# A change to a kernel

A Trainium2 kernel in raw Bass. Each change is traced through the code before it is run; then its result is given, and at the end why.

## The inputs

From the reference program:

~~~python
D_MODEL = 1024
BATCH = 1
SEQ = 512
DEPTH = 1
HEAD_DIM = 64
N_DIFF_HEADS = 4
DIFF_V_DIM = 2 * HEAD_DIM
N_SB_HEADS = 8
DIFF_QK_WIDTH = N_DIFF_HEADS * 2 * HEAD_DIM
DIFF_V_WIDTH = N_DIFF_HEADS * DIFF_V_DIM
SB_WIDTH = N_SB_HEADS * HEAD_DIM
MIX_WIDTH = DIFF_V_WIDTH + SB_WIDTH
QKV_WIDTH = 2 * DIFF_QK_WIDTH + DIFF_V_WIDTH + 3 * SB_WIDTH
QKV_SPLITS = (DIFF_QK_WIDTH, 2 * DIFF_QK_WIDTH, 2 * DIFF_QK_WIDTH + DIFF_V_WIDTH,
              2 * DIFF_QK_WIDTH + DIFF_V_WIDTH + SB_WIDTH,
              2 * DIFF_QK_WIDTH + DIFF_V_WIDTH + 2 * SB_WIDTH)
D_FF = 2816
CONV_WIDTH = 3
N_BUCKETS = 32
MAX_DISTANCE = 128
Q_BLOCK = 128
RMS_EPS = 1e-6
MIX_WIDTH_2 = D_MODEL
NSA_HEADS = MIX_WIDTH_2 // 2 // HEAD_DIM
NSA_KV_HEADS = 2
SWA_HEADS = MIX_WIDTH_2 // 2 // HEAD_DIM
SWA_KV_HEADS = 2
CMP_BLOCK = 32
CMP_STRIDE = 16
CMP_HIDDEN = 256
SEL_BLOCK = 64
SEL_TOPK = 16
SEL_Q_CHUNK = 64
NSA_WINDOW = 512
SWA_WINDOW = 128
BAND_BLOCK = 128
N_NSA_BRANCHES = 3
def setup_inputs(seed=0):
    out = dict(first_inputs(seed))
    for name, value in second_inputs(seed + 1).items():
        if name != "x":
            out[name + "_2"] = value
    return out
def setup_inputs(seed=0):
    import zlib
    import numpy as np
    out = dict(_drawn_inputs(seed))
    spreads = {}
    factors = {'lambda_q1': 3.721,
     'lambda_k1': 2.7,
     'lambda_q2': 64.0,
     'conv_b': 6.533,
     'cmp_k_pos_2': 27.021,
     'cmp_k_b1_2': 64.0,
     'cmp_v_b1_2': 21.551,
     'swa_sinks_2': 6.992}
    for name, (base, spread) in spreads.items():
        noise = np.random.default_rng([zlib.crc32(name.encode()), seed]).standard_normal(out[name].shape)
        drawn = base * np.exp(spread * noise) if base else spread * noise
        out[name] = jnp.asarray(drawn.astype(out[name].dtype))
    for name, factor in factors.items():
        out[name] = (out[name] * factor).astype(out[name].dtype)
    return out
~~~

## The kernel

This version passes the check below. Parts that the changes do not touch are left out, as marked.

~~~python
from contextlib import ExitStack
import math
import numpy as np
import concourse.bass as bass
from concourse import mybir
F32 = mybir.dt.float32
F32R = mybir.dt.float32r
I32 = mybir.dt.int32
ALU = mybir.AluOpType
ACT = mybir.ActivationFunctionType
AX_X = mybir.AxisListType.X
P = 128
T = 512
TB = T // P
D = 1024
KC = D // P
HD = 64
# ... lines 18 to 20 left out
RING = 6
AHEAD = RING - 1
DEEP = 4
# ... lines 24 to 30 left out
CMP_BLOCK, CMP_STRIDE, CMP_HID = 32, 16, 256
NCMP = (T - CMP_BLOCK) // CMP_STRIDE + 1
# ... lines 33 to 73 left out
            order += list(range(16, 20))
    order += [24 + j for j in WO_ORDER] + list(range(U_UP1, U_MIX))
    order += [U_MIX + MIX_AT[name] for name in MIX_FIRST]
    order += list(range(U_MIX + 13, U_MIX + 17))
    order += [U_MIX + (17 + CMP_AT[name] if name in CMP_AT else MIX_AT[name]) for name in FILL2_TASKS]
    return order + [U_WO2 + j for j in WO_ORDER] + list(range(U_UP3, N_UNITS))
MIX_AT = {n: i for i, n in enumerate(("q0", "q1", "q2", "q3", "ks", "kw", "kc", "vc",
                                      "qb0", "qb1", "qb2", "qb3", "kb"))}
CMP_AT = {f"{n}{t}": 4 * s + t for s, n in enumerate(("cmp_k", "cmp_v")) for t in range(4)}
MIX_FIRST = ["ks", "kw", "q0", "q1"]
FILL2_TASKS = (["kc", "vc", "q2"] + [f"cmp_k{t}" for t in range(4)] + ["q3"]
               + [f"cmp_v{t}" for t in range(4)] + ["kb", "qb0", "qb1", "qb2", "qb3"])
ORDER = unit_order()
def fill2_unit(name):
    return U_FILL2 + FILL2_TASKS.index(name)
def chunk_unit(ci):
    return (4 if ci < 4 else 8) + ci
CHUNK_BANK = [4, 5, 7, 6] + [7 - ci % 2 for ci in range(4, 16)]
EVAC2 = [n for n in MIX_FIRST + FILL2_TASKS if n in MIX_AT]
BANK2 = {"ks": 0, "kw": 1, "q0": 2, "q1": 3, "vc": 7}
NAT_BANK = [4, 5, 7, 2]
TURN_ORDER = [[c if kind == "diff" else 4 + c for kind, c in GROUPS1], [0, 1, 2, 3, 4, 6, 5, 7]]
FILL2 = [4] * 48 + [6] * 4 + [0] + [6] * 4 + [0] + [3] * 8 + [0] + [3] * 8 + [0] + [3] * 8
FILL2 = FILL2 + [(0, 4), 0] + [(0, 4), (3, 0)] * 5 + [(3, 12), (12, 6), 6]
def fill2_steps(name):
    return sum(12 if n in CMP_AT else 24 for n in FILL2_TASKS[:FILL2_TASKS.index(name) + 1])
def filled(table, count):
    total = 0
    for n, f in enumerate(table):
        total += sum(f) if isinstance(f, tuple) else f
        if total >= count:
            return n
    raise AssertionError(count)
FILL1 = ([7] * 8 + [8] * 4) * 2 + [7] * 8 + [6] * 4 + [5] * 4 + [4] * 3
FILL1 = FILL1 + [(0, 4)] * 2 + [(3, 4)] * 4 + [(3, 12), (12, 6)]
def turn_steps(g):
    return 4 * (g + 1) + 3 * max(0, g - 1)
NEXT_LATE = {14: 46, 15: 49}
def bucket_runs():
    exact = N_BUCKETS // 2
    runs = [(b, b, b) for b in range(exact)]
    d = np.arange(exact, T)
    large = exact + (np.log(d.astype(np.float32) / exact) / math.log(MAX_DISTANCE / exact)
                     * (N_BUCKETS - exact)).astype(np.int32)
    large = np.minimum(large, N_BUCKETS - 1)
    for b in range(exact, N_BUCKETS):
        at = d[large == b]
        if len(at):
            runs.append((b, int(at[0]), int(at[-1])))
    return runs
def build(nc, weights, x_t, params, rows, table_t, bias_line, out_t):
    with ExitStack() as top:
        def sem(name):
            return top.enter_context(nc.semaphore(name))
        def sb(name, shape, dtype=F32, ctx=top):
            return ctx.enter_context(nc.sbuf_tensor(name, shape, dtype))
        row = sb("row", [P, N_ROW])
        epsc = sb("epsc", [P, 1])
        rcol = sb("rcol", [P, TB])
        sb("gap0", [P, 8])
        w_hi = sb("w_hi", [P, RING, UNIT], F32R)
        with ExitStack() as scope:
            stage = sb("stage", [P, RING, UNIT], ctx=scope)
# ... lines 137 to 149 stand in the diff
        with ExitStack() as scope:
            Y2 = sb("Y2", [P, KC, T], ctx=scope)
        H_hi = sb("H_hi", [P, KC, T], F32R)
        H_lo = sb("H_lo", [P, KC, T], F32R)
        with ExitStack() as scope:
            A = sb("A", [P, FC, T], ctx=scope)
            A_hi = sb("A_hi", [P, DEEP, T], F32R, scope)
            A_lo = sb("A_lo", [P, DEEP, T], F32R, scope)
            conv = sb("conv", [P, 2, 2, T], ctx=scope)
        with ExitStack() as scope:
            with ExitStack() as inner:
                kp_hi_flat = sb("kp_hi", [P, 2 * T], F32R, inner)
                kp_lo_flat = sb("kp_lo", [P, 2 * T], F32R, inner)
            L1 = sb("L1", [P, 2, T], ctx=scope)
            scratch = sb("scratch", [P, 2 * T], ctx=scope)
            with ExitStack() as inner:
                C = sb("C", [P, 8, T], ctx=inner)
            with ExitStack() as inner:
                K_f = sb("K_f", [P, 2, T], ctx=inner)
                QF = sb("QF", [P, 6, T], ctx=inner)
                B_f = sb("B_f", [P, T], ctx=inner)
                QB = sb("QB", [P, 4, T], ctx=inner)
            with ExitStack() as inner:
                T_hi = sb("T_hi", [P, KC, T], F32R, inner)
            QK = sb("QK", [P, 16, T], ctx=scope)
            V = sb("V", [P, 2, TB, T], ctx=scope)
            O = sb("O", [P, TB, D], ctx=scope)
            with ExitStack() as inner:
                T_lo = sb("T_lo", [P, KC, T], F32R, inner)
            strip = sb("strip", [P, 8, T], ctx=scope)
            L0 = sb("L0", [P, 2, T], ctx=scope)
            ident_r = sb("ident_r", [P, P], F32R, scope)
            mask_r = sb("mask_r", [P, P], F32R, scope)
            cdist = sb("cdist", [P, P], ctx=scope)
            kc2 = sb("kc2", [P, 64], ctx=scope)
            hid = sb("hid", [P, 2, 2, 2 * NCMP], ctx=scope)
        W, WT = sq, tmp
        line = O[0:N_DIFF, 0, 0:LINE]
        kpair = V[:, 1, 0:2, :]
        def as_windows(t):
            return t[:, 0:16 * 2 * NCMP].rearrange("p (j n) -> p j n", j=16)
        kp_hi, kp_lo = as_windows(kp_hi_flat), as_windows(kp_lo_flat)
        kp = as_windows(scratch)
        def LM(m, n):
            return (L0, L1)[m][:, n % 2, :]
        def hidden(s):
            return QF[0:2 * NCMP, 0, s * CMP_HID:(s + 1) * CMP_HID]
        HOME2 = {"ks": K_f[:, 0, :], "kw": K_f[:, 1, :], "kb": B_f[:, :], "kc": QF[:, 0, :], "vc": QF[:, 1, :]}
        for r in range(4):
            HOME2[f"q{r}"], HOME2[f"qb{r}"] = QF[:, 2 + r, :], QB[:, r, :]
        vc4 = QF[:, 0, :]
        def cmp_L(g):
            return L1[:, g, :]
        def cmp_PT(h):
            return scratch[:, bass.ts(h, P)]
        def swa_strip(h):
            home = V[:, 1, h // 2, :]
            return home[:, (h % 2) * 256:(h % 2 + 1) * 256]
        PS = top.enter_context(nc.psum_tensor("PS", [P, 8, T], F32))
        def pc(name, k, n=1):
            a, _ = PARAMS[name]
            return par[:, a + k:a + k + n]
        loaded = [sem(f"loaded{i}") for i in range(RING)]
        hi_done = sem("hi_done")
        lo_done = sem("lo_done")
        unit_done = sem("unit_done")
        x_loaded = [sem(f"x_loaded{i}") for i in range(4)]
# ... lines 217 to 222 stand in the diff
        out_done = sem("out_done")
        block = top.enter_context(nc.Block())
        y_done = [sem(f"y_done{i}") for i in range(3)]
        unit_end = {}
        _ended = 0
        for _u in range(N_UNITS):
            _last = [(U_DN1, 0), (U_DN2, 1), (U_DN3, 2)]
            _of = [i for d, i in _last if d + FC - 2 <= _u < d + FC]
            if _of:
                unit_end[_u] = (y_done[_of[0]], KC)
            else:
                _ended += 1
                unit_end[_u] = (unit_done, _ended)
        def wait_unit(eng, u):
            done, count = unit_end[u]
            eng.wait_ge(done, count)
        norm_summed = sem("norm_summed")
        norm_log = sem("norm_log")
        norm_inverse = sem("norm_inverse")
        STAT = 6
        norms = []
        class Norm:
            def __init__(self, name, at, kind, src, before=None, stay=(), order=range(KC)):
                self.name, self.at, self.src, self.before, self.stay, self.order = name, at, src, before, stay, order
                self.total = rstd[:, :] if before is None else conv[:, 0, 0, :]
                if before is None and at > 1:
                    self.ready = sem(f"{name}_ready")
                self.fold = kind == "fold"
                self.adds = KC - 1 if self.fold else KC - 3 if kind == "final" else KC - 2
                self.banks = (2, 4) if kind == "final" else (STAT, 2)
                self.passed = 1 if self.fold else 2
                for other in norms:
                    self.passed += other.passes
# ... lines 256 to 261 stand in the diff
                    self.done = sem(f"{name}_done")
                else:
                    self.scaled = sem(f"{name}_scaled")
                if kind == "post":
                    self.x_done = sem(f"{name}_x_done")
            def wait_ready(self, eng, k):
                if self.at == 1:
                    eng.wait_ge(x_loaded[k // 2] if k else x0_loaded, 16)
                elif self.before is None:
                    eng.wait_ge(self.ready, k + 1)
                else:
                    eng.wait_ge(self.before.x_done, k + 1)
            def place(self, k):
                return PS[:, k, :] if k in self.stay else self.src[:, k, :]
        n_attn_pre = Norm("attn_pre", 1, "fold", X)
        n_attn_post = Norm("attn_post", 2, "post", QK, stay=(KC - 1,))
        n_ffn_pre = Norm("ffn_pre", 3, "fold", X, n_attn_post)
        n_ffn_post = Norm("ffn_post", 4, "post", Y2, stay=[k for k in range(KC) if k not in MOVED])
        n_ffn1 = Norm("ffn1", 5, "fold", X, n_ffn_post)
        n_mix = Norm("mix", 6, "fold", X)
        n_ffn2 = Norm("ffn2", 7, "fold", X, order=WO_ORDER)
        n_final = Norm("final", 8, "final", X)
        def halves():
            return [slice(0, T // 2), slice(T // 2, T)]
        def act_square(act, n, k, src):
            if k >= 2:
                act.wait_ge(n.added, max(1, k - 2))
            if n.fold or k < KC - 1:
                act.activation(sq[:, k % 2, :], src, ACT.Square).then_inc(n.squared, 1)
            else:
                for cols in halves():
                    act.activation(sq[:, k % 2, cols], src[:, cols], ACT.Square).then_inc(n.squared, 1)
        def dve_add(dve, n, k):
            dve.wait_ge(n.squared, k + 1)
            if k >= 2:
# ... lines 297 to 321 stand in the diff
                act.activation(rstd[:, cols], PS[:, n.banks[half], cols], ACT.Ln, bias=epsc[:, 0:1]).then_inc(norm_log, 1)
                act.wait_ge(norm_log, count)
                act.activation(rstd[:, cols], rstd[:, cols], ACT.Exp, scale=-0.5).then_inc(norm_inverse, 1)
        def act_fold(act, n, k):
            n.wait_ready(act, k)
            c = n.order[k]
            act.activation(H_hi[:, c, :], X[:, c, :], ACT.Copy, scale=pc(n.name, c)).then_inc(n.hi, 1)
        def act_norm(act, n):
            for k in range(KC):
                act_square(act, n, k, X[:, k, :])
            act_inverse(act, n)
        def dve_fold(dve, n, k):
            dve.wait_ge(n.hi, k + 1)
            c = n.order[k]
            dve.scalar_tensor_tensor(out=H_lo[:, c, :], in0=X[:, c, :], scalar=pc(n.name, c),
                                     in1=H_hi[:, c, :].bitcast(F32), op0=ALU.mult,
                                     op1=ALU.subtract).then_inc(n.done, 1)
# ... lines 339 to 344 stand in the diff
            for part in ([range(units - late), range(units - late, units)] if late else [range(units)]):
                pe.wait_ge(lo_done, u0 + part[-1] + 1)
                for k in range(KC):
                    pe.wait_ge(n.hi, k + 1)
                    c = n.order[k]
                    for j in part:
                        for w in (w_hi, w_lo):
                            pe.matmul(PS[:, j, :], w[:, (u0 + j) % RING, bass.ts(c, P)], H_hi[:, c, :],
                                      start=(k == 0 and w is w_hi), stop=False)
            for j in range(units):
                for k in range(KC):
                    if j == 0:
                        pe.wait_ge(n.done, k + 1)
                    c = n.order[k]
                    m = pe.matmul(PS[:, j, :], w_hi[:, (u0 + j) % RING, bass.ts(c, P)], H_lo[:, c, :],
                                  start=False, stop=(k == KC - 1))
                m.then_inc(unit_done, 1)
        def dve_post(dve, n):
            for half, cols in enumerate(halves()):
                dve.wait_ge(norm_inverse, n.passed - 1 + half)
                dve.scalar_tensor_tensor(out=tmp[:, 0, cols], in0=n.place(0)[:, cols], scalar=pc(n.name, 0),
                                         in1=rstd[:, cols], op0=ALU.mult, op1=ALU.mult).then_inc(n.scaled, 1)
                dve.wait_ge(n.scaled, half + 1)
                add = dve.tensor_tensor(X[:, 0, cols], X[:, 0, cols], tmp[:, 0, cols], ALU.add)
            add.then_inc(n.x_done, 1)
            for k in range(1, KC):
                if k >= 2:
                    dve.wait_ge(n.x_done, k - 1)
                dve.scalar_tensor_tensor(out=tmp[:, k % 2, :], in0=n.place(k), scalar=pc(n.name, k),
                                         in1=rstd[:, :], op0=ALU.mult, op1=ALU.mult).then_inc(n.scaled, 1)
                dve.wait_ge(n.scaled, k + 2)
                dve.tensor_tensor(X[:, k, :], X[:, k, :], tmp[:, k % 2, :], ALU.add).then_inc(n.x_done, 1)
        def split_matmul(pe, out, w_slot, w_cols, h_hi, h_lo, first, last, skip=False):
            a, b = w_hi[:, w_slot, w_cols], w_lo[:, w_slot, w_cols]
            pe.matmul(out, a, h_hi, start=first, stop=False, skip_group_check=skip)
            pe.matmul(out, a, h_lo, start=False, stop=False, skip_group_check=skip)
            return pe.matmul(out, b, h_hi, start=False, stop=last, skip_group_check=skip)
        def pe_chunk(pe, slot, bank, hi=H_hi, lo=H_lo):
            for k in range(KC):
                m = split_matmul(pe, PS[:, bank, :], slot, bass.ts(k, P), hi[:, k, :], lo[:, k, :],
                                 k == 0, k == KC - 1)
            m.then_inc(unit_done, 1)
        def pe_token_unit(pe, u, t, banks, width, free=None):
            for tb in range(TB):
                for kk in range(2):
                    k = 2 * t + kk
                    wh = w_hi[:, u % RING, kk * T:kk * T + width]
                    wl = w_lo[:, u % RING, kk * T:kk * T + width]
                    hh, hl = H_hi[:, k, bass.ts(tb, P)], H_lo[:, k, bass.ts(tb, P)]
                    o = PS[:, banks[tb], 0:width]
                    if free and kk == 0 and tb in free:
                        pe.wait_ge(*free[tb])
                    pe.matmul(o, hh, wh, start=(k == 0), stop=False)
                    pe.matmul(o, hh, wl, start=False, stop=False)
                    m = pe.matmul(o, hl, wh, start=False, stop=(k == KC - 1))
            m.then_inc(unit_done, 1)
        def act_hi(act, u):
            if u < N_UNITS:
                slot = u % RING
                act.wait_ge(loaded[slot], 16 * (u // RING + 1))
                act.activation(w_hi[:, slot, :], stage[:, slot, :], ACT.Copy).then_inc(hi_done, 1)
        def act_next(act, u):
            act_hi(act, u + AHEAD)
        def pool_lo(pool, u):
            slot = u % RING
            pool.wait_ge(hi_done, u + 1)
            for half in range(2):
                cols = bass.ts(half, T)
                lo = pool.tensor_tensor(w_lo[:, slot, cols], stage[:, slot, cols], w_hi[:, slot, cols].bitcast(F32),
                                        ALU.subtract)
# ... lines 415 to 425 left out
        def pe_ffn(pe, inst, u_up, u_dn, norm):
# ... lines 427 to 434 left out
            for f in range(FC - 2):
# ... lines 436 to 438 left out
                for at, m in enumerate(FIRST_ORDER if f == 0 else range(KC)):
                    if f == 0 and at in (2, 4, 6):
                        pe.wait_ge(zs, z0 + 2 * FC - 6 + at)
                    mm = split_matmul(pe, PS[:, m, :], slot, bass.ts(m, P), A_hi[:, f % DEEP, :], A_lo[:, f % DEEP, :],
                                      f == 0, False)
                mm.then_inc(unit_done, 1)
            pe.wait_ge(lo_done, u_dn + FC)
            for m in LAST_ORDER[inst]:
                for f in (FC - 2, FC - 1):
                    if m == LAST_ORDER[inst][0]:
                        pe.wait_ge(a_lo_done, inst * FC + f + 1)
                    mm = split_matmul(pe, PS[:, m, :], (u_dn + f) % RING, bass.ts(m, P), A_hi[:, f % DEEP, :],
                                      A_lo[:, f % DEEP, :], False, f == FC - 1)
                mm.then_inc(y_done[inst], 1)
        def act_ffn(act, inst, u_up, u_dn, convolved):
            g0 = inst * FC
            def split(f):
# ... lines 456 to 458 left out
                act.activation(A_hi[:, f % DEEP, :], A[:, f, :], ACT.Copy).then_inc(a_hi_done, 1)
# ... lines 460 to 492 left out
        def dve_strip(dve, h):
            dve.wait_ge(const_done, 16)
            dve.tensor_scalar(strip[:, h, :], L0[:, 1, :], slope(h), None, ALU.mult).then_inc(strips_done[1], 1)
        def dve_ffn(dve, inst, u_up, u_dn, convolved):
# ... lines 497 to 503 left out
            def split(f):
                dve.wait_ge(a_hi_done, g0 + f + 1)
                dve.tensor_tensor(A_lo[:, f % DEEP, :], A[:, f, :], A_hi[:, f % DEEP, :].bitcast(F32),
                                  ALU.subtract).then_inc(a_lo_done, 1)
# ... lines 508 to 605 left out
        for items in (items1, items2):
            pre, at = 0, 0
            for n, it in enumerate(items):
# ... lines 609 to 611 left out
                it.bank = [(it.map0 + m) % 3 for m in range(len(it.maps))]
# ... lines 613 to 632 left out
        T_PS, PV_PS = 3, 5
# ... lines 634 to 670 left out
        def pe_attn(pe, a, fill=None, per_item=()):
# ... lines 672 to 675 left out
            for n in range(len(items) + 3):
# ... lines 677 to 683 left out
                if it is not None and (it.kind == "diff" or n % 2 == 0):
# ... lines 685 to 688 left out
                    for cols in pieces(it.nk):
                        last = cols.stop == it.nk
                        for x, m in maps:
                            q, k = x.maps[m]
                            mm = pe.matmul(PS[:, x.bank[m], cols], q, k[:, cols], start=True,
                                           stop=(not last or x.kind != "sb"))
                            if last and (x.kind == "soft" or m == 1):
                                mm.then_inc(a.qk_done, 1)
                    if it.kind == "sb":
                        for x, m in maps:
                            pe.matmul(PS[:, x.bank[0], x.nk - P:x.nk], ident_r[:, :], mask_r[:, :],
                                      start=False, stop=True).then_inc(a.qk_done, 1)
                run_fill(early)
                if 2 <= n < len(items) + 2:
# ... lines 703 to 706 left out
                    for kb in range(it.nk // P):
                        mm = pe.transpose(PS[:, T_PS + it.n % 2, bass.ts(kb, P)], W[:, it.n % 2, bass.ts(kb, P)], ident[:, :])
                    mm.then_inc(a.turned, 1)
                run_fill(late)
                if n >= 3:
# ... lines 712 to 715 left out
                    for kb in range(it.nk // P):
                        mm = pe.matmul(PS[:, PV_PS, 0:it.dv], WT[:, it.n % 2, bass.ts(kb, P)], it.v[kb],
                                       start=(kb == 0), stop=(kb == it.nk // P - 1))
                    mm.then_inc(a.pv_done, 1)
                for what in a.hooks["pe"].get(n, []):
                    what(pe)
        def act_attn(act, a, link, after):
            items = a.items
            for n in range(len(items) + 2):
                for what in a.hooks["act0"].get(n, []):
                    what(act)
                if n < len(items) and items[n].kind == "sb":
# ... lines 728 to 734 left out
                    c = link(act.activation(z, PS[:, it.bank[0], 0:it.nk], ACT.Abs))
# ... lines 736 to 757 left out
                if n >= 2:
# ... lines 759 to 762 left out
                    act.activation(WT[:, it.n % 2, 0:it.nk], PS[:, T_PS + it.n % 2, 0:it.nk], ACT.Copy).then_inc(a.wt_ready, 1)
                for what in a.hooks["act"].get(n, []):
                    what(act)
        def dve_attn(dve, a, link, after):
            items = a.items
            for n in range(len(items) + 4):
# ... lines 769 to 782 left out
                if n < len(items):
# ... lines 784 to 790 left out
                    S = PS[:, it.bank[0], 0:it.nk]
                    if it.kind == "sb":
# ... lines 793 to 798 left out
                        dve.tensor_tensor(z, S, z, ALU.subtract).then_inc(a.s_read, 1)
                    else:
                        for m in range(len(it.maps)):
                            dve.tensor_tensor_reduce(
                                out=LM(m, n)[:, 0:it.nk], in0=PS[:, it.bank[m], 0:it.nk], in1=it.bias,
# ... lines 804 to 836 left out
        def pe_turn1(pe, b, g):
            k, bank = TURN_ORDER[b][g], 7
# ... lines 839 to 848 left out
            for i in range(TB):
                mm = pe.transpose(PS[:, bank, bass.ts(i, P)], O[:, i, bass.ts(k, P)], ident[:, :])
                if i == TB - 1:
                    mm.then_inc(o_turned[b], 1)
# ... lines 853 to 856 left out
        def act_turn1(act, b, g):
            act.wait_ge(o_turned[b], g + 1)
            act.activation(turned(b, g)[0], PS[:, 7, :], ACT.Copy).then_inc(o_hi[b], 1)
        def dve_turn1(dve, b, g):
            hi, lo = turned(b, g)
            dve.wait_ge(o_hi[b], g + 1)
            dve.tensor_tensor(lo, PS[:, 7, :], hi.bitcast(F32), ALU.subtract).then_inc(o_split[b], 1)
        def pe_wo1(pe, b, at, groups):
            u, j = (U_WO, U_WO2)[b] + at, WO_ORDER[at]
            for g in groups:
                hi, lo = turned(b, g)
                pe.wait_ge(o_split[b], g + 1)
                cols = bass.ts(TURN_ORDER[b][g], P)
                for x, (w, h) in enumerate(((w_hi, hi), (w_hi, lo), (w_lo, hi))):
                    mm = pe.matmul(PS[:, j, :], w[:, u % RING, cols], h, start=(g == 0 and x == 0),
                                   stop=(g == 7 and x == 2))
                    if g == 7 and x == 2:
                        mm.then_inc(unit_done, 1)
                    yield
        def pe_chunk_steps(pe, u, bank):
            pe.wait_ge(lo_done, u + 1)
            for k in range(KC):
                for x, (w, h) in enumerate(((w_hi, H_hi), (w_hi, H_lo), (w_lo, H_hi))):
                    mm = pe.matmul(PS[:, bank, :], w[:, u % RING, bass.ts(k, P)], h[:, k, :],
                                   start=(k == 0 and x == 0), stop=(k == KC - 1 and x == 2))
                    if k == KC - 1 and x == 2:
                        mm.then_inc(unit_done, 1)
# ... lines 884 to 902 left out
        def pe_mlp(pe, name):
# ... lines 904 to 913 left out
            for j4 in range(4):
                j, cols = 4 * t + j4, slice(j4 * CMP_HID, (j4 + 1) * CMP_HID)
                pe.matmul(o, kp_hi[:, j, :], w_hi[:, u % RING, cols], start=(j == 0), stop=False)
                yield
                pe.matmul(o, kp_hi[:, j, :], w_lo[:, u % RING, cols], start=False, stop=False)
                yield
                mm = pe.matmul(o, kp_lo[:, j, :], w_hi[:, u % RING, cols], start=False, stop=(j == 15))
                if j4 == 3:
                    mm.then_inc(unit_done, 1)
# ... lines 923 to 961 left out
        def head_group(p):
            heads = 1 if GROUPS1[p][0] == "diff" else 2
            k = TURN_ORDER[0][p]
            cols = O[:, :, bass.ts(k, P)]
            done = groups1[p + 1] if p < 7 else len(items1)
            return cols, heads, done
        def pool_head_square(p):
            def what(pool):
                cols, _, done = head_group(p)
                pool.wait_ge(at1.o_done, done)
                z = scratch[:, 0:T].rearrange("p (i d) -> p i d", i=TB)
                pool.tensor_tensor(z, cols, cols, ALU.mult).then_inc(head_sq, 1)
            return what
        def pool_head_scale(p):
            def what(pool):
                cols, heads, _ = head_group(p)
                pool.wait_ge(head_root, p + 1)
                if heads == 1:
                    x = cols
# ... lines 981 to 987 left out
                else:
                    x = cols.rearrange("p i (h d) -> p i h d", h=2)
# ... lines 990 to 1031 left out
        def pe_rcol(pe, n):
            pe.wait_ge(norm_inverse, n.passed)
            for tb in range(TB):
                mm = pe.transpose(PS[:, STAT, bass.ts(tb, P)], rstd[:, bass.ts(tb, P)], ident[:, :])
            mm.then_inc(rcol_turned, 1)
        def dve_rcol(dve, b):
            dve.wait_ge(rcol_turned, b + 1)
            dve.tensor_copy(rcol[:, :], PS[:, STAT, :].rearrange("p (b c) -> p b c", b=TB)[:, :, 0]).then_inc(rcol_done, 1)
# ... lines 1040 to 1059 left out
        def act_windows(s):
            def what(act):
                act.wait_ge(cm["kp"], s + 1)
                act.activation(kp_hi, kp, ACT.Copy).then_inc(cm["kp_hi"], 1)
            return what
        def pool_windows_lo(s):
            def what(pool):
                pool.wait_ge(cm["kp_hi"], s + 1)
                pool.tensor_tensor(kp_lo, kp, kp_hi.bitcast(F32), ALU.subtract).then_inc(cm["kp_lo"], 1)
            return what
        def act_hidden(s):
            def what(act):
                act.wait_ge(cm["raw"], 64)
                wait_unit(act, fill2_unit(("cmp_k3", "cmp_v3")[s]))
                act.activation(hidden(s), PS[0:2 * NCMP, 7, 0:CMP_HID], ACT.Copy).then_inc(cm["mlp"], 1)
            return what
        def pe_hidden(pe):
            pe.wait_ge(cm["mlp"], 2)
            for s in range(2):
                for half in range(2):
                    at = s * CMP_HID + half * P
                    mm = pe.transpose(PS[:, 7, at:at + 2 * NCMP], hidden(s)[:, bass.ts(half, P)],
                                      ident[0:2 * NCMP, 0:2 * NCMP])
            mm.then_inc(cm["pre_t"], 1)
# ... lines 1084 to 1091 left out
        def pe_second(pe):
# ... lines 1093 to 1097 left out
            for i in range(4):
                for g in range(2):
                    for half in range(2):
                        mm = pe.matmul(PS[32 * i:32 * i + NCMP, 7, g * HD:(g + 1) * HD],
                                       hid[:, 1, half, g * NCMP:(g + 1) * NCMP], pc("w2_v", half * HD, HD),
                                       start=(half == 0), stop=(half == 1))
            mm.then_inc(cm["kv"], 1)
# ... lines 1105 to 1108 left out
        def act_second(act):
            act.wait_ge(cm["kv"], 1)
            act.wait_ge(cm["none"], 2)
            for g in range(2):
                rows = slice(g * HD, (g + 1) * HD)
                act.activation(kc2[rows, g * 32:g * 32 + NCMP], PS[rows, 7, P:P + NCMP], ACT.Copy).then_inc(cm["kv_sb"], 1)
            for i in range(4):
                rows = slice(32 * i, 32 * i + NCMP)
                act.activation(vc4.rearrange("p (g i d) -> p g i d", g=2, i=TB)[rows, :, i, :],
                               PS[rows, 7, 0:2 * HD].rearrange("p (g d) -> p g d", g=2), ACT.Copy).then_inc(cm["kv_sb"], 1)
        def pe_cmp_s(half):
            def what(pe):
# ... lines 1121 to 1123 left out
                for r in (2 * half, 2 * half + 1):
                    for i in range(TB):
                        mm = pe.matmul(PS[:, 7, bass.ts(4 * (r % 2) + i, 64)], QF[:, 2 + r, bass.ts(i, P)], kc2[:, :],
                                       start=True, stop=True)
                mm.then_inc(cm["s"], 1)
# ... lines 1129 to 1148 left out
        def dve_cmp_shift(g):
            def what(dve):
# ... lines 1151 to 1158 left out
                dve.tensor_tensor(cmp_logits(g), cmp_logits(g), mx.unsqueeze(2).to_broadcast([P, 16, NCMP]),
                                  ALU.subtract).then_inc(cm["l"], 1)
# ... lines 1161 to 1189 left out
        def pe_cmp_turn(g):
            def what(pe):
# ... lines 1192 to 1195 left out
                for r in range(4):
                    mm = pe.transpose(PS[:, 7, bass.ts(r, P)], cmp_L(g)[:, bass.ts(r, P)], ident[:, :])
                mm.then_inc(cm["t"], 1)
            return what
        def act_cmp_turn(g):
            def what(act):
                act.wait_ge(cm["t"], g + 1)
                act.activation(scratch[:, bass.ts(g, T)], PS[:, 7, :], ACT.Copy).then_inc(cm["pt"], 1)
            return what
        def pe_cmp_pv(pair):
            def what(pe):
# ... lines 1207 to 1209 left out
                for h in (2 * pair, 2 * pair + 1):
                    mm = pe.matmul(PS[:, 7, bass.ts(h % 2, 256)], cmp_PT(h), vc4[:, bass.ts(h // 4, 256)], start=True, stop=True)
                mm.then_inc(cm["pv"], 1)
# ... lines 1213 to 1230 left out
            hook(at2, "pool", at + 2, pool_windows_lo(s))
        for s in range(2):
            hook(at2, "act0", filled(FILL2, fill2_steps(("cmp_k3", "cmp_v3")[s])) + 1, act_hidden(s))
        at = filled(FILL2, fill2_steps("cmp_v3")) + 2
        hook(at2, "pe", at, pe_hidden)
        hook(at2, "act", at + 1, act_gelu)
        hook(at2, "dve0", at + 2, dve_blank_values)
        hook(at2, "pe", at + 3, pe_second)
        hook(at2, "act", at + 4, act_second)
        for half in range(2):
            hook(at2, "dve", at + 3 + half, dve_cmp_blank(half))
            hook(at2, "pe", at + 5 + 3 * half, pe_cmp_s(half))
            hook(at2, "dve", at + 6 + 3 * half, dve_cmp_logits(half))
        for g in range(2):
            hook(at2, "dve", at + 10 + 2 * g, dve_cmp_shift(g))
            hook(at2, "act", at + 11 + 2 * g, act_cmp_exp(g))
            hook(at2, "dve", at + 14 + 2 * g, dve_cmp_probs(g))
            hook(at2, "dve", at + 15 + 2 * g, dve_cmp_weigh(g))
            hook(at2, "pe", at + 17 + 2 * g, pe_cmp_turn(g))
            hook(at2, "act", at + 18 + 2 * g, act_cmp_turn(g))
        for pair in range(4):
            hook(at2, "pe", at + 21 + 2 * pair, pe_cmp_pv(pair))
            hook(at2, "dve", at + 22 + 2 * pair, dve_cmp_add(pair))
        for g in range(6):
            at = filled(FILL2, fill2_steps("qb3") + turn_steps(g)) + 1
            hook(at2, "act0", at, lambda act, g=g: act_turn1(act, 1, g))
            hook(at2, "dve0", at, lambda dve, g=g: dve_turn1(dve, 1, g))
        @block.sync
        def _(sp):
            def load(u0, u1):
                for u in range(u0, u1):
                    if u >= RING:
                        wait_unit(sp, u - RING)
                    sp.dma_start(stage[:, u % RING, :], weights[ORDER[u]]).then_inc(loaded[u % RING], 16)
            first = weights[ORDER[0]]
            sp.dma_start(stage[:, 0, 0:T], first[:, 0:T]).then_inc(w0_loaded, 16)
            sp.dma_start(stage[:, 0, T:UNIT], first[:, T:UNIT]).then_inc(loaded[0], 16)
            sp.dma_start(X[:, 1, :], x_t[:, 1, :]).then_inc(x_loaded[0], 16)
            load(1, 2)
            for pair in range(1, 4):
                sp.dma_start(X[:, 2 * pair:2 * pair + 2, :], x_t[:, 2 * pair:2 * pair + 2, :]).then_inc(x_loaded[pair], 16)
                if pair < 3:
                    load(pair + 1, pair + 2)
            sp.dma_start(par[:, KC:], params[:, KC:]).then_inc(par_loaded, 16)
            sp.dma_start(tab[:, :], table_t).then_inc(tab_loaded, 16)
            sp.dma_start(row[:, :], rows.to_broadcast([P, N_ROW])).then_inc(row_loaded, 16)
            load(4, fill2_unit("kc") + RING)
            sp.wait_ge(qk_evac[1], EVAC2.index("kc") + 1)
            for s in range(2):
                if s == 1:
                    load(fill2_unit("kc") + RING, fill2_unit("vc") + RING + 1)
                    sp.wait_ge(cm["kp"], 1)
                    sp.wait_ge(qk_evac[1], EVAC2.index("vc") + 1)
                for g in range(2):
                    src = QF[g * HD:(g + 1) * HD, s, :]
                    sp.dma_start(kpair[0:HD, g, :], src).then_inc(cm["raw"], 16)
                    sp.dma_start(kpair[HD:P, g, 0:T - 1], src[:, 1:T]).then_inc(cm["raw"], 16)
            load(fill2_unit("vc") + RING + 1, N_UNITS)
            for k in range(KC):
                sp.wait_ge(n_final.scaled, k + 1)
                sp.dma_start(out_t[:, k, :], Y2[:, k, :]).then_inc(out_done, 16)
            sp.wait_ge(out_done, 16 * KC)
        @block.gpsimd
        def _(pool):
# ... lines 1295 to 1301 stand in the diff
            pool.wait_ge(const_done, 4)
            pool.affine_select(out=ident[:, :], in_=ident[:, :], compare_op=ALU.not_equal, fill=1.0, base=0,
                               pattern=[[-1, P]], channel_multiplier=1).then_inc(const_done, 1)
            pool.affine_select(out=strip[:, N_DIFF, 0:P], in_=strip[:, N_DIFF, 0:P], compare_op=ALU.is_gt, fill=MASKED,
                               base=0, pattern=[[-1, P]], channel_multiplier=1).then_inc(const_done, 1)
            pool.wait_ge(const_done, 6)
            pool.tensor_copy(ident_r[:, :], ident[:, :]).then_inc(const_done, 1)
            pool.tensor_copy(mask_r[:, :], strip[:, N_DIFF, 0:P]).then_inc(const_done, 1)
            pool.wait_ge(w0_hi, 1)
            pool.tensor_tensor(w_lo[:, 0, 0:T], stage[:, 0, 0:T], w_hi[:, 0, 0:T].bitcast(F32),
                               ALU.subtract).then_inc(w0_lo, 1)
            pool.wait_ge(hi_done, 1)
            pool.tensor_tensor(w_lo[:, 0, T:UNIT], stage[:, 0, T:UNIT], w_hi[:, 0, T:UNIT].bitcast(F32),
                               ALU.subtract).then_inc(lo_done, 1)
            run(1, 2)
            for u in range(2, 5):
                pool.wait_ge(n_attn_pre.done, 2 * u)
                run(u, u + 1)
            run(5, chunk_unit(4) + AHEAD)
            pool_attn(pool, at1)
            run(U_WO + AHEAD, U_UP2 + 12)
            pool.wait_ge(n_ffn1.done, KC)
            di, ci = L0[:, 0, :].bitcast(I32), tmp[:, 0, 0:P].bitcast(I32)
            dist, cd = L0[:, 1, :], cdist[:, :]
            pool.iota(di, pattern=[[-1, T]], base=3 * P, channel_multiplier=1).then_inc(const_done, 1)
            pool.iota(ci.rearrange("p (i c) -> p i c", i=4),
                      pattern=[[P, 4], [-CMP_STRIDE, 32]], base=-(CMP_BLOCK - 1), channel_multiplier=1).then_inc(const_done, 1)
            pool.wait_ge(const_done, 10)
            pool.tensor_copy(dist, di).then_inc(const_done, 1)
            pool.tensor_copy(cd, ci).then_inc(const_done, 1)
            pool.wait_ge(const_done, 12)
            pool.affine_select(out=WT[:, 1, 0:256], in_=dist[:, 256:512], compare_op=ALU.is_ge, fill=FAR,
                               base=P, pattern=[[-1, 256]], channel_multiplier=1).then_inc(const_done, 1)
            pool.wait_ge(const_done, 13)
            pool.affine_select(out=WT[:, 1, 0:256], in_=WT[:, 1, 0:256], compare_op=ALU.is_gt, fill=FAR,
                               base=0, pattern=[[1, 256]], channel_multiplier=-1).then_inc(const_done, 1)
            pool.affine_select(out=dist, in_=dist, compare_op=ALU.is_ge, fill=FAR,
                               base=3 * P, pattern=[[-1, T]], channel_multiplier=1).then_inc(const_done, 1)
            pool.affine_select(out=cd.rearrange("p (i c) -> p i c", i=4),
                               in_=cd.rearrange("p (i c) -> p i c", i=4), compare_op=ALU.is_ge, fill=FAR,
                               base=-(CMP_BLOCK - 1), pattern=[[P, 4], [-CMP_STRIDE, 32]], channel_multiplier=1).then_inc(const_done, 1)
            run(U_UP2 + 12, U_NAT + 3 + AHEAD)
            pool_attn(pool, at2)
            run(U_WO2 + AHEAD, N_UNITS)
        @block.scalar
        def _(act):
            count = [0]
            def link(ins):
                ins.then_inc(act_self, 1)
                count[0] += 1
                return count[0]
            def after(c):
                act.wait_ge(act_self, c)
            act.dma_start(X[:, 0, :], x_t[:, 0, :]).then_inc(x0_loaded, 16)
            act.dma_start(par[:, 0:KC], params[:, 0:KC]).then_inc(gain_loaded, 16)
            act.wait_ge(w0_loaded, 16)
            act.activation(w_hi[:, 0, 0:T], stage[:, 0, 0:T], ACT.Copy).then_inc(w0_hi, 1)
            act.wait_ge(gain_loaded, 16)
            act_fold(act, n_attn_pre, 0)
            act.wait_ge(loaded[0], 16)
            act.activation(w_hi[:, 0, T:UNIT], stage[:, 0, T:UNIT], ACT.Copy).then_inc(hi_done, 1)
            act_fold(act, n_attn_pre, 1)
            act_hi(act, 1)
            for pair in range(1, 4):
                for k in (2 * pair, 2 * pair + 1):
                    act_fold(act, n_attn_pre, k)
                act_hi(act, pair + 1)
# ... lines 1369 to 1380 left out
            for ci in range(4):
# ... lines 1382 to 1385 left out
                if ci == 1:
                    act.wait_ge(rcol_done, 1)
                    for tb in range(TB):
                        act.activation(V[:, 1, tb, :], PS[:, tb, :], ACT.Copy,
# ... lines 1390 to 1405 left out
            for at, j in enumerate(WO_ORDER):
                wait_unit(act, U_WO + at)
                act_square(act, n_attn_post, at, PS[:, j, :])
                if at < KC - 1:
                    act.activation(QK[:, j, :], PS[:, j, :], ACT.Copy).then_inc(n_attn_post.ready, 1)
# ... lines 1411 to 1420 left out
            for k, m in enumerate(LAST_ORDER[0]):
                act.wait_ge(y_done[0], k + 1)
                act_square(act, n_ffn_post, k, PS[:, m, :])
                if m in MOVED:
                    act.activation(Y2[:, m, :], PS[:, m, :], ACT.Copy).then_inc(y_moved, 1)
# ... lines 1426 to 1448 left out
            for tb in (3, 0, 1, 2):
                act.activation(V[:, 0, tb, 0:NAT2], PS[:, NAT_BANK[tb], 0:NAT2], ACT.Copy,
# ... lines 1451 to 1471 left out
        def _(pe):
            pe.wait_ge(const_done, 1)
# ... lines 1474 to 1503 left out
            pe.wait_ge(const_done, 8)
# ... lines 1505 to 1543 left out
        def _(dve):
# ... lines 1545 to 1581 left out
            after(link(dve.tensor_tensor(small[:, 0:1], small[:, 5:6], small[:, 4:5], ALU.subtract)))
            after(link(dve.tensor_scalar(small[:, 0:1], small[:, 0:1], LAM_INIT, None, ALU.subtract)))
            dve.wait_ge(const_done, 8)
# ... lines 1585 to 1588 left out
            for k in range(1, n_attn_post.adds + 1):
# ... lines 1590 to 1595 left out
            for k in range(1, n_ffn_post.adds + 1):
# ... lines 1597 to 1633 left out
            for k in range(KC):
                residual(2, n_final, k)
                if 2 <= k <= n_final.adds + 1:
                    dve_add(dve, n_final, k - 1)
            for half, cols in enumerate(halves()):
                dve.wait_ge(norm_inverse, n_final.passed - 1 + half)
                first = dve.scalar_tensor_tensor(out=Y2[:, 0, cols], in0=X[:, 0, cols], scalar=pc("final", 0),
                                                 in1=rstd[:, cols], op0=ALU.mult, op1=ALU.mult)
# ... lines 1642 to 1645 left out
def kernel(**inp):
# ... lines 1647 to 1652 left out
    def by_token(w):
        wide = np.zeros((D, T), f32)
        wide[:, :w.shape[1]] = w
        return wide.reshape(4, 2, P, T).transpose(0, 2, 1, 3).reshape(4, P, UNIT)
    def up(w):
        w = w.reshape(D, 2, FC, P).transpose(0, 2, 1, 3).reshape(D, 2 * FF)
        return chunks(w)
    def pairs(w):
        return w.reshape(D, 2, 4, HD).transpose(0, 2, 1, 3).reshape(D, 8 * HD)
# ... lines 1662 to 1665 left out
    qk = np.stack([a.reshape(D, 4, P) for a in (dq, dk, sq_, sk)], axis=2).reshape(D, 16 * P)
# ... lines 1667 to 1681 left out
    def cols(v):
        return np.asarray(v).reshape(-1, P).T
    params = np.concatenate(
        [cols(inp[n]) for n in ("attn_pre_norm", "attn_post_norm", "ffn_pre_norm", "ffn_post_norm",
# ... lines 1686 to 1704 left out
    return np.ascontiguousarray(out.transpose(2, 1, 0).reshape(1, T, D))
~~~

## The check

Each version is built for the chip and then run in the instruction-level simulator with its race detector on. The run must end, and the outputs must be finite and agree with the reference within bounds. A version can fail by a data race, a semaphore race, a deadlock, NaN or inf, wrong values, a read of memory that it has not written, or a refusal by the build. The simulator fills memory that was never written with NaN and refuses most reads of bytes that still belong to an earlier tile.

## Change 1, to the kernel above

~~~diff
--- before.py
+++ after.py
@@ -137,13 +137,15 @@
         w_lo = sb("w_lo", [P, RING, UNIT], F32R)
         X = sb("X", [P, KC, T])
         par = sb("par", [P, N_PARAMS])
-        ones = sb("ones", [P, P])
+        ones = sb("ones", [P, P], F32R)
         ident = sb("ident", [P, P])
         stat = sb("stat", [P, 4, 8])
         small = sb("small", [P, 64])
         tab = sb("tab", [N_DIFF, N_BUCKETS])
         gates = sb("gates", [P, TB, 3 * N_NSA])
         sb("gap1", [P, 8])
+        with ExitStack() as scope:
+            sq_parts = sb("sq_parts", [P, 2, T], F32R, scope)
         sq = sb("sq", [P, 2, T])
         rstd = sb("rstd", [P, T])
         tmp = sb("tmp", [P, 2, T])
@@ -217,6 +219,7 @@
         x0_loaded, w0_loaded, w0_hi, w0_lo, gain_loaded = map(sem, ("x0_loaded", "w0_loaded", "w0_hi", "w0_lo", "gain_loaded"))
         par_loaded, row_loaded, tab_loaded = map(sem, ("par_loaded", "row_loaded", "tab_loaded"))
         const_done = sem("const_done")
+        ones_filled = sem("ones_filled")
         dve_self = sem("dve_self")
         act_self = sem("act_self")
         line_out = sem("line_out")
@@ -256,6 +259,7 @@
                 self.passes = 1 if self.fold else 2
                 norms.append(self)
                 self.squared = sem(f"{name}_squared")
+                self.total_hi, self.total_lo = sem(f"{name}_total_hi"), sem(f"{name}_total_lo")
                 self.added = sem(f"{name}_added")
                 if kind == "fold":
                     self.hi = sem(f"{name}_hi")
@@ -297,25 +301,38 @@
                 dve.wait_ge(n.added, k - 1)
             dve.tensor_tensor(n.total, sq[:, 0, :] if k == 1 else n.total, sq[:, k % 2, :],
                               ALU.add).then_inc(n.added, 1)
+        def total_part(part):
+            return sq_parts[:, part, :]
+        def act_total(act, n):
+            act.wait_ge(n.added, n.adds)
+            act.activation(total_part(0), n.total, ACT.Copy).then_inc(n.total_hi, 1)
+        def dve_total(dve, n):
+            dve.wait_ge(n.total_hi, 1)
+            dve.tensor_tensor(total_part(1), n.total, total_part(0).bitcast(F32), ALU.subtract).then_inc(n.total_lo, 1)
         def pe_stat(pe, n):
+            if n.fold:
+                pe.wait_ge(n.total_lo, 1)
+                for part in range(2):
+                    mm = pe.matmul(PS[:, STAT, :], ones[:, :], total_part(part), start=(part == 0), stop=(part == 1))
+                mm.then_inc(norm_summed, 1)
+                return
             pe.wait_ge(n.added, n.adds)
-            if n.fold:
-                pe.matmul(PS[:, STAT, :], ones[:, :], n.total, start=True, stop=True).then_inc(norm_summed, 1)
-                return
             for bank, cols in zip(n.banks, halves()):
-                pe.matmul(PS[:, bank, cols], ones[:, :], n.total[:, cols], start=True, stop=False)
+                pe.matmul(PS[:, bank, cols], ones[:, :].bitcast(F32), n.total[:, cols], start=True, stop=False)
             for k in range(n.adds + 1, KC - 1):
                 pe.wait_ge(n.squared, k + 1)
                 for bank, cols in zip(n.banks, halves()):
-                    pe.matmul(PS[:, bank, cols], ones[:, :], sq[:, k % 2, cols], start=False, stop=False)
+                    pe.matmul(PS[:, bank, cols], ones[:, :].bitcast(F32), sq[:, k % 2, cols], start=False, stop=False)
             for half, (bank, cols) in enumerate(zip(n.banks, halves())):
                 pe.wait_ge(n.squared, KC + half)
-                pe.matmul(PS[:, bank, cols], ones[:, :], sq[:, (KC - 1) % 2, cols], start=False,
+                pe.matmul(PS[:, bank, cols], ones[:, :].bitcast(F32), sq[:, (KC - 1) % 2, cols], start=False,
                           stop=True).then_inc(norm_summed, 1)
         def pe_warm(pe, count):
             for _ in range(count):
-                pe.matmul(PS[:, 0, 0:P], ones[:, :], ones[:, :], start=True, stop=True)
+                pe.matmul(PS[:, 0, 0:P], ones[:, :].bitcast(F32), ones[:, :].bitcast(F32), start=True, stop=True)
         def act_inverse(act, n):
+            if n.fold:
+                act_total(act, n)
             for half, cols in enumerate([slice(0, T)] if n.fold else halves()):
                 count = n.passed - n.passes + half + 1
                 act.wait_ge(norm_summed, count)
@@ -339,6 +356,7 @@
         def dve_norm(dve, n, wait=True):
             for k in range(1, n.adds + 1):
                 dve_add(dve, n, k)
+            dve_total(dve, n)
             if wait:
                 dve.wait_ge(norm_inverse, n.passed)
         def pe_first(pe, n, u0, units, late=0):
@@ -1295,7 +1313,9 @@
             def run(u0, u1):
                 for u in range(u0, u1):
                     pool_lo(pool, u)
-            pool.memset(ones[:, :], 1.0 / D).then_inc(const_done, 1)
+            pool.memset(ident[:, :], 1.0 / D).then_inc(ones_filled, 1)
+            pool.wait_ge(ones_filled, 1)
+            pool.tensor_copy(ones[:, :], ident[:, :]).then_inc(const_done, 1)
             pool.memset(ident[:, :], 0.0).then_inc(const_done, 1)
             pool.memset(epsc[:, :], EPS).then_inc(const_done, 1)
             pool.memset(strip[:, N_DIFF, 0:P], 0.0).then_inc(const_done, 1)
~~~

### Trace

1. The diff, in order.
 - `ones` changes dtype from F32 to F32R, same [P, P] shape.
 - `sq_parts`, [P, 2, T] F32R, is allocated in a scope that closes just before `sq`.
 - New semaphore `ones_filled`, plus `total_hi` and `total_lo` for each Norm.
 - New `total_part`, `act_total` and `dve_total`. `pe_stat` for folds becomes two F32R matmuls into bank 6. The other uses of `ones` gain `.bitcast(F32)`.
 - `act_inverse` calls `act_total` for folds. `dve_norm` calls `dve_total` after its adds.
 - Pool fills `ident` with 1/D, waits, copies to `ones`, then zeroes `ident`.

2. Space and aliasing. `sq_parts` takes 2 × 512 × 4 = 4096 bytes per partition. Its scope closes at once and `sq`, of the same size, is allocated next. This is the same scope idiom the file uses for `stage` and `w_lo`, so `sq_parts[:, i, :]` covers `sq[:, i, :]`. Neither this nor `ones` (512 bytes before and after) adds space. The question becomes whether the squares are still needed when the parts are written.

3. Writer of part 0. `act_total` waits `n.added >= n.adds`. For a fold, `self.adds = KC - 1` = 7. The adds run k = 1..7: k = 1 reads sq[0] and sq[1], k = 4 reads sq[0], k = 6 reads sq[0], k = 7 reads sq[1]. Each increments `added` once, so 7 means that both slots have been read for the last time and `n.total` is final. ACT wrote the squares, and the same count shows those writes complete, since each add waits `squared >= k + 1`. Overwriting sq[0] is ordered.

4. Writer of part 1. `dve_total` waits `total_hi >= 1`. That increment comes after the `added >= 7` wait, so DVE's own k = 7 add, which reads sq[1] and writes `n.total`, has completed by semaphore and not merely by queue position. The same wait makes part 0 readable. Both operands are written before the read, and sq[1] is free.

5. Reader of both parts. `pe_stat` waits `total_lo >= 1`, which follows `total_hi`; both parts are complete. Matmul 0 has start=True and stop=False, matmul 1 start=False and stop=True, into the same 512 columns of bank 6. One group fills exactly one 2 KiB bank. `norm_summed` is raised once, on the second matmul, as the old single matmul raised it once, so `n.passed = 1 + ...` still counts correctly.

6. Can `n.total` be overwritten under its new readers? For attn_pre, mix and ffn2 it is `rstd`. ACT writes rstd with Ln only after `act.wait_ge(norm_summed, count)`. That follows PE, which follows `total_lo` (DVE's read done) and `total_hi` (ACT's read done). For ffn_pre and ffn1 it is `conv[:, 0, 0, :]`; both new reads complete before `norm_summed`, on which the old protection of PE's read of `conv` also rested. No new exposure shows here.

7. Can a later write of `sq` hit the parts while PE reads them? The next norm's first two squares carry no wait of their own (`if k >= 2`). They are on ACT, though, and ACT passes the `norm_summed` wait in `act_inverse` first. `W = sq` serves attention; its inputs are projections scaled with the inverse, which comes after `norm_summed`. The exact W writes are in lines left out, so only this dependence can be stated.

8. Does any wait form a cycle? ACT: eight squares, `added >= 7`, `total_hi`, then `norm_summed`. DVE: seven adds, `total_hi`, `total_lo`, then the optional `norm_inverse` wait. PE: `total_lo`, two matmuls. With the adds in `dve_norm`, DVE needs nothing from ACT beyond the squares and `total_hi`, so the chain advances.

9. Is `dve_total` reached for every fold? There are five folds: attn_pre, ffn_pre, ffn1, mix, ffn2. `act_inverse` always runs `act_total`, but `dve_total` stands only in `dve_norm`. The printed explicit add loops are for attn_post, ffn_post and final, none of them folds, and `pe_stat` leaves those on the old `added` and `squared` waits. The DVE calls for mix and ffn2 lie in omitted lines; a fold whose adds were inlined there would leave PE at `total_lo` for ever. Nothing printed shows such a loop.

10. Single-use semaphores. `total_hi` and `total_lo` are made per Norm, each Norm runs once, and each has one incrementer and a wait of 1. No two increments compete. The 17 added semaphores count against the 256 on the core, of which some are reserved; the full total cannot be formed.

11. Legality and rounding. PE gets F32R `ones` with F32R parts, matching types, as `w_hi` with `H_hi`. ACT Copy into F32R and tensor_tensor with `.bitcast(F32)` into F32R repeat the w_hi/w_lo forms. DVE's operands are in SBUF, each starting at partition 0, which avoids the quadrant hazard of the Trainium skill's VectorE page. The F32 matmuls see both operands as F32. `ones` holds 1/1024, a power of two, exact under any rounding. The high part plus the rounded residual keeps the total nearly to fp32, so the mean square does not drift.

12. The Pool start. `memset(ident, 1.0 / D)` increments `ones_filled`; the wait of 1 precedes the copy, so the copy's read is ordered. The copy increments `const_done` first, then the memsets of `ident`, `epsc` and `strip`: still 4 in all, matching `pool.wait_ge(const_done, 4)`. PE's `pe.wait_ge(const_done, 1)` still names the write of `ones`.

13. Does `memset(ident, 0.0)` race with the copy's read of `ident`? No wait stands between them. The Trainium skill's GPSIMD engine page says that core k serves partitions 16k..16k+15 of every instruction and starts the next one when it has finished its share; its warning concerns partitions that a different core wrote. Copy and memset cover the same partitions on the same cores, so each core has read its share before zeroing it. The page warns about reading stale bytes, and this is write after read. The write after write against the first memset is covered by `ones_filled`. A small doubt remains: `dve_post` does put a wait, `n.x_done, k - 1`, on a comparable reuse of `tmp`, on another engine.

14. Weighing. The riskiest new accesses are the parts laid over `sq`, closed by `act.wait_ge(n.added, n.adds)` and the `total_hi`, `total_lo`, `norm_summed` chain. Remaining doubts, in the order met: the unguarded reuse of `ident` (a possible data race), then an unseen inlined fold (a hang). Neither is shown as a fault by the printed code. The forecast is a pass.

Verdict before the run: it passes the check (chance of passing: 70 in 100).

### Result

The version failed with a data race.

~~~text
RaceCondition: Single-core race (core 0)
WRITE(ident) without proper synchronization with prior op READ(ident) which is Pool instruction #6, but this WRITE is only synchronized with Pool instructions through #5.
Prior Instruction I-612 :  PL TensorCopy wait:S[ones_filled]>=1 out=[dt.float32r@ones_set:[[128, 128], [1, 128]]] in=[dt.float32@ident_set:[[128, 128], [1, 128]]]  update:S[const_done]++1
Current Instruction I-613 :  PL Memset out=[dt.float32@ident_set:[[128, 128], [1, 128]]] mode=Const constant=0  update:S[const_done]++1
~~~

## Trying a fix

Step 13 met this fault and then excused it: I-613, `pool.memset(ident[:, :], 0.0)`, overwrites what I-612, the copy into `ones`, reads as Pool instruction #6, while the `ones_filled` wait covers Pool only through #5. The repair needs a wait on the copy's own `const_done` increment.

~~~diff
--- before.py
+++ after.py
@@ -1317,4 +1317,5 @@
             pool.wait_ge(ones_filled, 1)
             pool.tensor_copy(ones[:, :], ident[:, :]).then_inc(const_done, 1)
+            pool.wait_ge(const_done, 1)
             pool.memset(ident[:, :], 0.0).then_inc(const_done, 1)
             pool.memset(epsc[:, :], EPS).then_inc(const_done, 1)
~~~

The copy raises `const_done` first, so the wait of 1 puts its read before the zeroing. The three memsets that raise the semaphore further come after the wait, so the count stays unambiguous, and the later waits of 4, 6 and 8 keep their totals. No cycle arises, since the copy needs only `ones_filled`. What remains is a second fault hidden so far, in the parts over `sq` or in a left-out DVE loop. Chance of passing: 80 in 100.

The patched version passed the check.

The run confirms that the wait cures the race; the patched version was not run on a chip. Neither fault that the forecast feared, in the parts over `sq` or in a left-out DVE loop, stopped it. The change is kept whole. Given up is the overlap of the copy with the memsets of `ident`, `epsc` and `strip`, of which only the first needs the order. The printed code shows no other place to mend.

## Why change 1 failed

The rule that decides the case comes from the message: a later Pool compute write needs a synchronisation that covers an earlier Pool compute read of the same bytes, and queue order does not count. Before the change, the memsets of `ones` and `ident` touched different buffers, so they needed no order between them.

On a chip, harm is unlikely (not run). Both instructions span 128 partitions from the same start, so each Q7 core handles the same 16 in both, and the Trainium skill's GPSIMD page has a core start the next instruction only after finishing its share. There the wait mainly satisfies the checker.

The trace in hindsight. Step 13 noted "No wait stands between them" and then closed on Q7 core behaviour. It assumed that the race detector grants this per-core order.

The printed code pointed the other way. `dve_post` guards a comparable same-engine reuse of `tmp` with `dve.wait_ge(n.x_done, k - 1)`, which the step itself cited and set aside as "on another engine". Pool's own start-up waits on `const_done` before the selects rewrite `ident`, and `ones_filled` was added for a dependence within Pool.

Step 14 named the pair as a doubt and still forecast a pass. Its other doubt, a hang through a fold without `dve_total`, did not appear in the patched version, which leaves that code alone. The sums in steps 2, 3, 10 and 12 recount correctly. Step 10 is too broad in giving every `total_hi` and `total_lo` an incrementer: in the printed code those of the three norms that are not folds are neither raised nor waited on, which does no harm.

To carry over. When a Pool compute instruction overwrites bytes that an earlier Pool compute instruction reads, as when a buffer is borrowed as a temporary source and then refilled, check for a semaphore wait or an explicit drain that covers the read before the write. This race detector does not accept Pool queue order for a write after a read between two Pool compute instructions.
